# A change to a kernel

A Trainium2 kernel in Tile for eight cores. Each change is traced through the code before it is run; then its result is given, and at the end why.

## The inputs

From the reference program:

~~~python
D_MODEL = 1024
BATCH = 1
SEQ = 128
DEPTH = 2
DEC_BATCH = 1
DEC_SEQ = 512
PAST_LEN = 128
GRID_W = 64
N_HEADS = 8
HEAD_DIM = 64
W_ATT = N_HEADS * HEAD_DIM
NA_ROWS = 8
NA_COLS = 16
NA_SPAN = 2 * NA_COLS
ROPE_BASE = 10000.0
Q_BLOCK = 128
W_CONV = 512
CONV_K = 31
W_POOL = 512
POOL_WINDOWS = (2, 4, 8, 16)
POOL_GROUP = W_POOL // len(POOL_WINDOWS)
W_SGU = 512
SGU_GROUPS = 4
SGU_GROUP_W = W_SGU // SGU_GROUPS
SGU_CHUNK = 128
N_BRANCH = 4
BRANCH_W = 512
N_EXPERTS = 16
EC_CAPACITY = 2
D_EXPERT = 1024
EPS = 1e-6
NEG_INF = -1e30
IN_SIZES = (W_ATT, W_ATT, W_ATT, 2 * W_CONV, W_POOL, W_SGU, W_SGU, N_BRANCH * D_MODEL)
D_IN = sum(IN_SIZES)
IN_SPLITS = tuple(int(s) for s in np.cumsum(IN_SIZES)[:-1])
kernel_name = "hybrid_diffusion_parallel_mixer_step"
~~~

The reference program's inputs, by name, type and shape, before any split over the cores:

~~~text
x_prompt: bfloat16 [1, 128, 1024]
x_sample: bfloat16 [1, 512, 1024]
cache_k: bfloat16 [1, 2, 8, 128, 64]
cache_v: bfloat16 [1, 2, 8, 128, 64]
c: bfloat16 [1, 1024]
c_ctx: bfloat16 [1024]
w_ada: bfloat16 [2, 1024, 6144]
b_ada: bfloat16 [2, 6144]
norm1_g: bfloat16 [2, 1024]
w_in: bfloat16 [2, 1024, 8192]
rpb: bfloat16 [2, 8, 15, 31]
conv_w: bfloat16 [2, 31, 512]
conv_b: bfloat16 [2, 512]
conv_ln_g: bfloat16 [2, 512]
conv_ln_b: bfloat16 [2, 512]
pool_w: bfloat16 [2, 4, 128, 128]
pool_scale: bfloat16 [2, 512]
sgu_ln_g: bfloat16 [2, 512]
sgu_ln_b: bfloat16 [2, 512]
sgu_w: bfloat16 [2, 4, 128, 128]
sgu_b: bfloat16 [2, 4, 128]
w_branch: bfloat16 [2, 4, 512, 1024]
w_out: bfloat16 [2, 1024, 1024]
norm2_g: bfloat16 [2, 1024]
w_router: bfloat16 [2, 1024, 16]
w1: bfloat16 [2, 16, 1024, 1024]
w3: bfloat16 [2, 16, 1024, 1024]
w2: bfloat16 [2, 16, 1024, 1024]
final_g: bfloat16 [1024]
~~~

## The kernel

This version passes the check below. Parts that the changes do not touch are left out, as marked.

~~~python
from contextlib import ExitStack
import numpy as np
import ml_dtypes
from concourse import mybir, bass
BF = mybir.dt.bfloat16
HF = mybir.dt.float16
F32 = mybir.dt.float32
I32 = mybir.dt.int32
ACT = mybir.ActivationFunctionType
ALU = mybir.AluOpType
AX = mybir.AxisListType
RG = [list(range(8))]
SYNC = mybir.DependencyInfo(mybir.DependencyClass.Sync, mybir.DependencyReason.DATA)
ALL = ("core_a", "core_b", "hbm")
T = 640
L = 512
EPS = 1e-6
def input_shard_spec():
    return {
        "w1": (None, ALL, None, None), "w3": (None, ALL, None, None), "w2": (None, ALL, None, None),
        "w_ada": (None, None, ALL), "b_ada": (None, ALL),
        "cache_k": (None, None, ALL, None, None), "cache_v": (None, None, ALL, None, None),
        "rpb": (None, ALL, None, None),
        "conv_w": (None, None, ALL), "conv_b": (None, ALL), "conv_ln_g": (None, ALL), "conv_ln_b": (None, ALL),
        "pool_w": (None, ("core_a", "core_b"), None, "hbm"), "pool_scale": (None, ALL),
        "sgu_ln_g": (None, ALL), "sgu_ln_b": (None, ALL),
        "sgu_w": (None, ("core_a", "core_b"), None, None), "sgu_b": (None, ("core_a", "core_b"), None),
        "w_branch": (None, None, None, ALL), "w_out": (None, None, ALL),
    }
C_I, C_TRI, C_ONE, C_I2, C_PERM, C_BO, C_IOTA, C_VAL, C_NEG, C_OHR = 0, 128, 256, 384, 448, 512, 514, 578, 706, 834
C_OHP = 834 + 1024
C_BF = C_OHP + 256
H_I, H_COS, H_SIN = 0, 128, 640
C_HF = 640 + 512
D_I, D_M64, D_M16 = 0, 128, 129
D_THR, D_ROW = 130, 140
D_F32 = 140 + 256
def _tables():
# ... lines 39 to 81 left out
    pc = np.zeros((8, 128, 40), np.float32)
# ... lines 83 to 87 left out
    for g, w in enumerate((2, 4, 8, 16)):
        def full(n):
            tt = np.arange(n)
            lo = np.clip(tt - w // 2, 0, n - 1)
            hi = np.clip(tt + w - w // 2 - 1, 0, n - 1)
            cnt = hi - lo + 1
            B = ((tt[:, None] >= lo[None]) & (tt[:, None] <= hi[None])) / cnt[None].astype(np.float32)
            return B - np.eye(n)
        B = full(512)
# ... lines 97 to 104 left out
def kernel(tc, ins, outs):
    nc = tc.nc
    pid = nc.partition_id()
    V, S, P, PE, SY = nc.vector, nc.scalar, nc.gpsimd, nc.tensor, nc.sync
    with ExitStack() as es:
        E_ = mybir.EngineType
# ... lines 111 to 114 left out
        pq = es.enter_context(tc.psum_pool(name="pq", bufs=4))
# ... lines 116 to 118 left out
        def big():
            cnt[0] += 1
            return pb.tile([128, 1024], F32, name=f"b{cnt[0]}", tag="b")
        def small(shape=(128, 512), dt=F32):
            cnt[0] += 1
            return pq.tile(list(shape), dt, name=f"s{cnt[0]}", tag="s")
        def at(tag, shape, dt):
            cnt[0] += 1
            return ap.tile(list(shape), dt, name=f"{tag}_{cnt[0]}", tag=tag)
        def wt(tag, shape, dt):
            cnt[0] += 1
            return wk.tile(list(shape), dt, name=f"{tag}_{cnt[0]}", tag=tag)
        def ct(name, shape, dt):
            return cp.tile(list(shape), dt, name=name)
        tbn, tfn, pcn, bandn, thn = _tables()
        THd = nc.inline_tensor(thn, name="THd")
        TH_ = ct("THT", [128, C_HF], HF)
# ... lines 136 to 139 left out
        TB = ct("TB", [128, C_BF], BF)
        TF = ct("TF", [128, D_F32], F32)
        PC = ct("PC", [128, 40], F32)
        BD = ct("BD", [128, 768], HF)
        CC = ct("CC", [128, 2, 8], BF)
        WAs = []
        def load_ada(l):
            WA = wp.tile([128, 8, 768], BF, name=f"WA{l}", tag="w")
            SY.dma_start(out=WA[:], in_=ins["w_ada"][l].rearrange("(p k) n -> p k n", k=8))
            WAs.append(WA)
        SY.dma_start(out=CC[:, 0, :], in_=ins["c"][0, :].rearrange("(p k) -> p k", k=8))
        S.dma_start(out=CC[:, 1, :], in_=ins["c_ctx"][:].rearrange("(p k) -> p k", k=8))
        load_ada(0)
        S.dma_start(out=TB[:, 0:C_VAL], in_=TBd[:, 0:C_VAL])
        PK = ct("PK", [32, 128], BF)
        V.memset(PK[:], 0.0)
        S.dma_start(out=PK[0:12, :], in_=ins["b_ada"][:, :].rearrange("l (i p) -> (l i) p", p=128))
        S.dma_start(out=PK[12:20, :], in_=ins["norm1_g"][0].rearrange("(i p) -> i p", p=128))
        S.dma_start(out=TH_[:, 0:128], in_=THd[:, 0:128])
        X0 = wp.tile([128, 5, 1024], BF, name="X0", tag="w")
        for t in (4, 0, 1, 2, 3):
            (SY if t in (0, 2) else S).dma_start(out=X0[:, t, :], in_=ins["x_prompt"][0] if t == 4 else ins["x_sample"][0, t * 128:(t + 1) * 128, :])
        IB = TB[:, C_I:C_I + 128]
        IH = TH_[:, H_I:H_I + 128]
        ONE = TB[:, C_ONE:C_ONE + 128]
        IF = TF[:, D_I:D_I + 128]
        VEC = ct("VEC", [128, 44], F32)
# ... lines 167 to 171 left out
        def load_vec():
            P.dma_start(out=PK3[0:2, :], in_=ins["norm1_g"][:, bass.ds(pid * 128, 128)])
            P.dma_start(out=PK3[2:4, :], in_=ins["norm2_g"][:, bass.ds(pid * 128, 128)])
            P.dma_start(out=PK3[4:5, :], in_=ins["final_g"][bass.ds(pid * 128, 128)].unsqueeze(0))
            for i, nm in enumerate(("conv_b", "conv_ln_g", "conv_ln_b", "pool_scale")):
                P.dma_start(out=PK2[2 * i:2 * i + 2, :].rearrange("l (h c) -> l h c", h=2), in_=ins[nm][:, :].unsqueeze(1).to_broadcast([2, 2, 64]))
            P.dma_start(out=TF[:], in_=TFd[:, :])
            P.dma_start(out=PC[:], in_=PCd[bass.ds(pid, 1), :, :].rearrange("o p f -> (o p) f"))
        def prep_vec():
            ptr = small((128, 1024), BF)
            PE.transpose(ptr[:, 0:5], PK3[:, :], IB[0:5, 0:5])
            PE.transpose(ptr[:, 12:20], PK2[:, :], IB[0:8, 0:8])
            V.tensor_copy(VEC[:, 20:25], ptr[:, 0:5])
            V.tensor_copy(VEC[:, 32:40], ptr[:, 12:20])
            V.tensor_scalar(out=VEC[:, 40:44], in0=ptr[:, 14:18], scalar1=0.5, scalar2=None, op0=ALU.mult)
        ONEK = ct("ONEK", [128, 1], BF)
        V.memset(ONEK[:], 1.0 / 1024)
        NHALF = ct("NHALF", [128, 8], F32)
        V.memset(NHALF[:], -0.5)
        def powm(dst, x, eps):
            p_, n_ = x.shape
            V.tensor_scalar(out=x, in0=x, scalar1=eps, scalar2=None, op0=ALU.add)
            P.tensor_tensor(out=dst, in0=x, in1=NHALF[0:p_, 0:n_], op=ALU.pow)
        def warm(n):
            w = small()
            for i in range(n):
                PE.matmul(w[:], IB, TB[:, 0:512], start=True, stop=True)
        XG = ct("XG", [128, 8, 650], HF)
        OB = ct("OB", [128, 8, 2, 640], HF)
        MG = ct("MG", [128, 8, 640], HF)
        MD = [ct(f"MD{l}", [128, 8, 12], F32) for l in range(2)]
        SCG = ct("SCG", [112, 8, 12], F32)
        SVG = ct("SVG", [128, 8, 10], F32)
        KVG = ct("KVG", [128, 8, 128], BF)
        LGG = ct("LGG", [128, 8, 85], F32)
        SLG = ct("SLG", [128, 8, 10], F32)
        YL = ct("YL", [128, 8, 128], HF)
        YP = ct("YP", [32, 8, 128], HF)
        XT = ct("XT", [128, 640], F32)
# ... lines 211 to 213 left out
        semi = [0]
        def bc(dst, src, rep=None, rea=None, acq=None):
            s = cc.sems[semi[0]]
            semi[0] += 1
            if rep:
                inc = cc.remote_dma_broadcast_einops(dst, src, remote_sem=s, repeat=rep)
            else:
                inc = cc.remote_dma_broadcast_einops(dst, src, remote_sem=s, rearrange=rea)
            cc.wait_inc(s, inc, acquire=[dst])
        AG = "R p f -> S p R f"
        CF = ct("CF", [128, 2, 8], F32)
        V.tensor_copy(CF[:], CC[:])
        CT_ = ct("CT_", [128, 2, 8], F32)
        S.activation(CT_[:], CF[:], ACT.Tanh, scale=0.5)
        V.scalar_tensor_tensor(out=CT_[:], in0=CT_[:], scalar=1.0, in1=CF[:], op0=ALU.add, op1=ALU.mult)
        CS = ct("CS", [128, 8, 4], BF)
        V.tensor_scalar(out=CS[:, :, 0:2], in0=CT_[:].rearrange("p s k -> p k s"), scalar1=0.5, scalar2=None, op0=ALU.mult)
        V.scalar_tensor_tensor(out=CS[:, :, 2:4], in0=CT_[:].rearrange("p s k -> p k s"), scalar=0.5, in1=CS[:, :, 0:2], op0=ALU.mult, op1=ALU.subtract)
        SELF = [ct(f"SELF{l}", [128, 6, 2], F32) for l in range(2)]
        GS = [ct(f"GS{l}", [128, 2, 2], F32) for l in range(2)]
        def mods(l):
            mods_send(l, mods_mm(l))
        def mods_mm(l):
            pm = small()
            for i in range(6):
                for k in range(8):
                    PE.matmul(pm[:, 4 * i:4 * i + 4], WAs[l][:, k, 128 * i:128 * i + 128], CS[:, k, :], start=k == 0, stop=k == 7)
            return pm
        def mods_send(l, pm):
            ms = ct(f"ms{l}", [128, 6, 2], F32)
            pv = pm[:, 0:24].rearrange("p (i s) -> p i s", s=4)
            V.tensor_tensor(out=ms[:], in0=pv[:, :, 0:2], in1=VEC[:, 6 * l:6 * l + 6].unsqueeze(2).to_broadcast([128, 6, 2]), op=ALU.add)
            last = V.tensor_tensor(out=ms[:], in0=pv[:, :, 2:4], in1=ms[:], op=ALU.add)
            bc(MD[l][:], ms[:].rearrange("p i s -> p (i s)"), rep=AG)
            return last
        def mods_self(l):
            mv = MD[l][:].rearrange("p r f -> p (r f)").rearrange("p (j b s) -> p j s b", b=8, s=2)
            tmp = at("AS", [128, 6, 2, 8], F32)
            for s in range(2):
                V.tensor_tensor(out=tmp[:, :, s, :], in0=mv[:, :, s, :], in1=PC[:, 0:8].unsqueeze(1).to_broadcast([128, 6, 8]), op=ALU.mult)
            V.tensor_reduce(out=SELF[l][:], in_=tmp[:], axis=AX.X, op=ALU.add)
            for nn, (jj, col) in enumerate(((1, 20 + l), (4, 22 + l))):
                V.tensor_scalar(out=GS[l][:, nn, :], in0=SELF[l][:, jj, :], scalar1=1.0, scalar2=VEC[:, col:col + 1], op0=ALU.add, op1=ALU.mult)
            V.tensor_scalar(out=SELF[l][:, 2, :], in0=SELF[l][:, 2, :], scalar1=0.5, scalar2=None, op0=ALU.mult)
        def mcol(l, j, k, s):
            i = (j * 8 + k) * 2 + s
            return MD[l][:].rearrange("p r f -> p (r f)")[:, i:i + 1]
        hist = []
        def paced(dma, depth=2, after=None):
            if len(hist) >= depth:
                tc.add_manual_dep(dma.ins, hist[-depth].ins.name, SYNC, reason="pace")
            if after is not None:
                tc.add_manual_dep(dma.ins, after.ins.name, SYNC, reason="window")
            hist.append(dma)
            return dma
        EW = {}
        def load_expert(nm, l, e, after=None):
            t = wp.tile([128, 8, 1024], BF, name=f"{nm}_{l}_{e}", tag="w")
            for q in range(4):
                paced(SY.dma_start(out=t[:, 2 * q:2 * q + 2], in_=ins[nm][l, e, 256 * q:256 * q + 256].rearrange("(k p) f -> p k f", p=128)), after=after)
            EW[nm, l, e] = t
        WINT = ct("WINT", [128, 8, 1152], BF)
        WBT = ct("WBT", [128, 2, 8, 128], BF)
        WOT = ct("WOT", [128, 8, 128], BF)
        W = WINT
        WSEG = ((384, 1536), (320, 1536), (64, 2048), (128, 3072), (0, 0), (192, 512), (256, 1024), (448, 3584))
        def load_win(l, which, after=None, pace=True):
            wv = ins["w_in"][l].rearrange("(k p) c -> p k c", p=128)
            def f(d):
                if pace:
                    paced(d, after=after)
                elif after is not None:
                    tc.add_manual_dep(d.ins, after.ins.name, SYNC, reason="window")
# ... lines 287 to 294 left out
        def load_wbo(l, after=None):
            for hf, sl, n in ((0, 0, 1), (1, 0, 2), (0, 1, 0), (1, 1, 3)):
                paced(SY.dma_start(out=WBT[hf * 64:hf * 64 + 64, sl, :, :], in_=ins["w_branch"][l, n].rearrange("(r c) d -> c r d", c=64)), after=after)
            paced(SY.dma_start(out=WOT[:], in_=ins["w_out"][l].rearrange("(k p) d -> p k d", p=128)), after=after)
        SM = {}
        def load_small(l, part):
            d = SM.setdefault(l, {})
            def ld(nm, shape, src, dt=BF):
                t = ct(f"{nm}{l}", shape, dt)
                SY.dma_start(out=t[:], in_=src)
                d[nm] = t
            if part == 0:
                t = ct(f"cw{l}", [31, 2, 64], BF)
                SY.dma_start(out=t[:], in_=ins["conv_w"][l].unsqueeze(1).to_broadcast([31, 2, 64]))
                d["cw"] = t
                ld("ck", [128, 64], ins["cache_k"][0, l, 0])
                ld("sgw", [128, 128], ins["sgu_w"][l, 0])
                ld("wr", [128, 8, 16], ins["w_router"][l].rearrange("(k p) e -> p k e", p=128))
                ld("wro", [128, 16], ins["w_router"][l, bass.ds(pid * 128, 128), :])
                return
            t = ct(f"lr{l}", [128, 265], BF)
            base = scr[l, 0:1]
            SY.dma_start(out=t[:], in_=bass.AP(tensor=base.tensor, offset=base.offset, ap=[[31, 8], [1, 16], [1, 265]]))
            d["lr"] = t
            ld("pw", [128, 64], ins["pool_w"][l, 0])
            ld("cv", [128, 64], ins["cache_v"][0, l, 0])
            ld("sgb", [1, 128], ins["sgu_b"][l, 0:1, :])
            t = ct(f"rows{l}", [128, 2, 64], BF)
            SY.dma_start(out=t[:, 0, :], in_=ins["sgu_ln_g"][l].partition_broadcast(128))
            SY.dma_start(out=t[:, 1, :], in_=ins["sgu_ln_b"][l].partition_broadcast(128))
            d["rows"] = t
        def prep_pe(l):
# ... lines 327 to 329 left out
            PE.transpose(pt[0:64, 0:128], d["ck"][:], IB)
            PE.transpose(pt[:, 128:256], d["sgw"][:], IB)
            tp = ct(f"tp{l}", [128, 34], BF)
            V.memset(tp[:], 0.0)
# ... lines 334 to 344 left out
        BIAS = ct("bias", [128, 4, 8, 32], BF)
        def build17(l):
            tp = SM[l]["tp"]
            for s in range(2):
                P.tensor_tensor(out=W17[:, :, s * 64:s * 64 + 64], in0=tp[:, (1 - s):(1 - s) + 33:2].unsqueeze(2).to_broadcast([128, 17, 64]),
                                in1=TB[:, C_I2:C_I2 + 64].unsqueeze(1).to_broadcast([128, 17, 64]), op=ALU.mult)
        def build_bias(l, V=V):
            lr = SM[l]["lr"]
            for n, off in enumerate((0, -8, -8, -16)):
                lv = lr[:, off + 16:off + 16 + 248]
                lv = bass.AP(tensor=lv.tensor, offset=lv.offset, ap=[lv.ap[0], [31, 8], [1, 32]])
                V.tensor_tensor(out=BIAS[:, n], in0=lv, in1=TB[:, C_VAL + 32 * n:C_VAL + 32 * n + 32].unsqueeze(1).to_broadcast([128, 8, 32]), op=ALU.mult)
                V.tensor_tensor(out=BIAS[:, n], in0=BIAS[:, n], in1=TB[:, C_NEG + 32 * n:C_NEG + 32 * n + 32].unsqueeze(1).to_broadcast([128, 8, 32]), op=ALU.add)
        scr = nc.dram_tensor("rpbpad", [2, 512], BF, kind="Internal")
        ZR = at("XR", [2, 512], BF)
# ... lines 360 to 372 left out
        XN0 = wp.tile([128, 5, 1024], HF, name="XN0", tag="w")
        r0 = ct("r0", [128, 5], F32)
        V.tensor_scalar(out=ss0[:], in0=ss0[:], scalar1=1.0 / 1024, scalar2=None, op0=ALU.mult)
        powm(r0[:], ss0[:], EPS)
        load_win(0, 5, after=ms_i, pace=False)
        SY.dma_start(out=ZR[:, 16:481], in_=ins["rpb"][:, 0].rearrange("l a b -> l (a b)"))
        load_small(0, 0)
        SY.dma_start(out=TH_[0:64, 128:C_HF], in_=THd[0:64, 128:C_HF])
        SY.dma_start(out=BD[:], in_=BDd[bass.ds(pid // 2, 1), :, :].rearrange("o p f -> (o p) f"))
        SY.dma_start(out=TB[:, C_VAL:C_OHR], in_=TBd[:, C_VAL:C_OHR])
        SY.dma_start(out=scr[:, :], in_=ZR[:])
        XO = at("UQ", [128, 5, 128], BF)
        SY.dma_start(out=XO[:, 0:4, :], in_=ins["x_sample"][0, :, bass.ds(pid * 128, 128)].rearrange("(t p) d -> p t d", p=128))
        SY.dma_start(out=XO[:, 4, :], in_=ins["x_prompt"][0, :, bass.ds(pid * 128, 128)])
        load_small(0, 1)
        load_win(0, 1)
        SY.dma_start(out=TB[0:16, C_OHR:C_BF], in_=TBd[0:16, C_OHR:C_BF])
        load_ada(1)
        load_wbo(0)
# ... lines 392 to 400 left out
        for s in range(2):
            V.scalar_tensor_tensor(out=GS0[:, :, s], in0=m1[:, :, s], scalar=1.0, in1=VEC[:, 12:20], op0=ALU.add, op1=ALU.mult)
        pa0 = big()
        def first_proj(k):
            PE.matmul(pa0[:, 0:512], W[:, k, 320:448], XG[:, k, 0:512], start=k == 0, stop=k == 7)
            PE.matmul(pa0[:, 512:640], W[:, k, 320:448], XG[:, k, 512:640], start=k == 0, stop=k == 7)
        for k in range(8):
            pt = small((128, 1024), HF)
# ... lines 409 to 412 left out
            if k % 2 == 0:
                V.tensor_scalar(out=XG[:, k, 0:512], in0=pt[:, 0:512], scalar1=GS0[:, k, 0:1], scalar2=mcol(0, 0, k, 0), op0=ALU.mult, op1=ALU.add)
                V.tensor_scalar(out=XG[:, k, 512:640], in0=pt[:, 512:640], scalar1=GS0[:, k, 1:2], scalar2=mcol(0, 0, k, 1), op0=ALU.mult, op1=ALU.add)
            else:
                S.activation(XG[:, k, 0:512], pt[:, 0:512], ACT.Identity, scale=GS0[:, k, 0:1], bias=mcol(0, 0, k, 0))
                S.activation(XG[:, k, 512:640], pt[:, 512:640], ACT.Identity, scale=GS0[:, k, 1:2], bias=mcol(0, 0, k, 1))
        for k in (5, 6, 7):
            first_proj(k)
        def startup_prep():
            prep_pe(0)
            prep_vec()
            build17(0)
            build_bias(0, P)
        load_expert("w1", 0, 0)
        def ssq_cols(out, x, eng=S):
            sq = at("tz", [128, 640], BF)
            S.activation(sq[:], x, ACT.Square)
            for t in range(5):
                PE.matmul(out[:, t:t + 1], sq[:, 128 * t:128 * t + 128], ONEK[:], start=True, stop=True)
        def hilo(dst, ps):
            d = dst[:, 640:650].bitcast(BF)
            V.tensor_copy(d[:, 0:5], ps[:, 0:5])
            V.tensor_tensor(out=d[:, 5:10], in0=ps[:, 0:5], in1=d[:, 0:5], op=ALU.subtract)
        def sumss(dst):
            t10 = wt("t10", [128, 10], F32)
            V.tensor_reduce(out=t10[:], in_=XG[:, :, 640:650].bitcast(BF).rearrange("p r t -> p t r"), axis=AX.X, op=ALU.add)
            return V.tensor_tensor(out=dst[:], in0=t10[:, 0:5], in1=t10[:, 5:10], op=ALU.add)
        def colbcast(dst, col, rows=128):
            PE.transpose(dst, col.to_broadcast([rows, 128]), IF[0:rows, 0:rows])
        def rstd(src, tag, dt=F32):
            o = at(tag, [128, 5], dt)
            powm(o[:], src[:], EPS)
            return o
        KG = 0.7978845608028654
        SPAN = (0, 8, 24, 32)
        SEG = ((0, 512), (512, 640))
        CT = {"a": (320, 0), "gu": (64, 1), "qg": (0, 2), "kv": (192, 3), "g0": (640, 4), "g1": (768, 5), "g2": (896, 6), "g3": (1024, 7)}
        E1 = {}
        def e1_pe():
            SH = at("SH", [128, 8, 2], HF)
            V.tensor_copy(SH[:], MD[1][:].rearrange("p r f -> p (r f)")[:, 0:16].rearrange("p (b s) -> p b s", s=2))
            pcc = small()
            for (w0, j) in list(CT.values())[:4]:
                for k in range(8):
                    PE.matmul(pcc[:, 2 * j:2 * j + 2], W[:, k, w0:w0 + 128], SH[:, k, :], start=k == 0, stop=k == 7)
            pcr = small()
            for s in range(2):
                for k in range(8):
                    PE.matmul(pcr[:, 64 * s:64 * s + 64], SH[:, k, s:s + 1].to_broadcast([128, 128]), W[:, k, 448:512], start=k == 0, stop=k == 7)
            E1["ps"] = (SH, pcc, pcr)
        def e1_evac():
            SH, pcc, pcr = E1["ps"]
            CCOL = at("CCOL", [128, 8, 2], F32)
            CHALF = at("CHALF", [128, 8, 2], F32)
            V.tensor_copy(CCOL[:, 0:4].rearrange("p j s -> p (j s)"), pcc[:, 0:8])
            V.tensor_scalar(out=CHALF[:, 0:4], in0=CCOL[:, 0:4], scalar1=0.5, scalar2=None, op0=ALU.mult)
            CROW = at("CROW", [128, 2, 64], F32)
            V.tensor_copy(CROW[:].rearrange("p s c -> p (s c)"), pcr[:, 0:128])
            E1["v"] = (SH, CCOL, CHALF, CROW)
        PIECE = ((0, 256), (256, 512), (512, 640))
        TL = {}
# ... lines 474 to 507 left out
        for l in range(2):
            D = SM[l]
            CCOL = CHALF = CROW = rr = None
            if l == 1:
# ... lines 512 to 516 left out
                SH, CCOL, CHALF, CROW = E1["v"]
# ... lines 518 to 528 left out
            def bcast_r():
                pr = small((128, 1024), HF)
                for t in range(5):
                    PE.transpose(pr[:, 128 * t:128 * t + 128], rh[:, t:t + 1].to_broadcast([128, 128]), IH)
                S.copy(R1[:], pr[:, 0:640])
            def proj(name):
                w0, j = CT[name]
                p = big()
                for k in range(8):
                    PE.matmul(p[:, 0:512], W[:, k, w0:w0 + 128], XG[:, k, 0:512], start=k == 0, stop=k == 7)
                    PE.matmul(p[:, 512:640], W[:, k, w0:w0 + 128], XG[:, k, 512:640], start=k == 0, stop=k == 7)
                return p
            def scaled(p):
                if l == 0:
                    return p
                t = wt("pt", [128, 640], HF)
                V.tensor_tensor(out=t[:], in0=p[:, 0:640], in1=R1[:], op=ALU.mult)
                return t
            def segs(step=1, off=0):
                if l == 0:
                    return ((0, slice(off, 640, step), slice(0, 640 // step)),)
                return tuple((s, slice(a + off, b, step), slice(a // step, b // step)) for s, (a, b) in enumerate(SEG))
            def tanh_half(out, src, j, p0=0, p1=128, step=1, off=0):
                for s, i_, o_ in segs(step, off):
                    kw = {} if l == 0 else dict(bias=CHALF[p0:p1, j, s:s + 1])
                    S.activation(out[p0:p1, o_], src[p0:p1, i_], ACT.Tanh, scale=0.5, **kw)
# ... lines 555 to 570 left out
            Y = at("Y", [128, 352], HF)
            P.memset(Y[:], 0.0)
            AS = at("AS", [128, 320], HF)
            UQB = at("UT", [128, 640], HF)
            UT, QB = UQB, UQB[0:64, :]
            TH = at("TH", [128, 320], HF)
            GT = at("GT", [128, 4, 640], HF)
# ... lines 578 to 583 left out
            ZS = MG[:, 0, :].rearrange("p (t c) -> p t c", c=128)
            VS = MG[:, 1, :].bitcast(F32).rearrange("p (t c) -> p t c", c=64)
            VQ = MG[:, 2, :].bitcast(F32).rearrange("p (t c) -> p t c", c=64)
            def tok(t):
                pz = small()
                for k in range(8):
                    PE.matmul(pz[:, 0:192], XG[:, k, 128 * t:128 * t + 128], W[:, k, 448:640], start=k == 0, stop=k == 7)
                if l == 0:
                    V.tensor_copy(VS[:, t, :], pz[:, 0:64])
                    S.copy(ZS[:, t, :], pz[:, 64:192])
                else:
                    V.scalar_tensor_tensor(out=VS[:, t, :], in0=pz[:, 0:64], scalar=rr[:, t:t + 1], in1=CROW[:, t // 4, :], op0=ALU.mult, op1=ALU.add)
                    S.activation(ZS[:, t, :], pz[:, 64:192], ACT.Copy, scale=rr[:, t:t + 1])
            for t in range(3):
                tok(t)
            t_ = scaled(p)
            for hf in range(2):
                addc(S, AS, t_, 0, 64 * hf, 64 * hf + 64, 2, hf)
            t_ = scaled(pgu)
            tanh_half(TH, t_, 1, 0, 64, 2, 0)
            addc(V, UT, t_, 1, 64, 128)
            for t in range(3, 5):
                tok(t)
            S.activation(VQ, VS, ACT.Square)
            t_ = scaled(proj("qg"))
            tanh_half(TH, t_, 2, 64, 128, 2, 1)
            addc(S if l == 0 else V, UQB, t_, 2, 0, 64, mul=0.125)
            V.scalar_tensor_tensor(out=Y[:, 8:264], in0=TH[:, 0:256], scalar=1.0, in1=AS[:, 0:256], op0=ALU.add, op1=ALU.mult)
# ... lines 612 to 614 left out
            UQ = at("XR", [128, 640], F32)
            u = UT[64:128, :]
            uq = UQ[64:128, :]
            KB = MG[:, 4, :]
            pkv = proj("kv")
            KR = MG[0:64, 5, 0:512]
            QR = MG[0:64, 6, 0:512].rearrange("p (n r c) -> p n r c", r=8, c=16)
            QP = MG[0:64, 7, 0:512].rearrange("p (n r c) -> p n r c", r=8, c=16)
            VK = MG[:, 5:7, 0:512].rearrange("p a (b c) -> p a b c", c=256)
            def unperm(tl):
                return tl.rearrange("p n r c -> p r n c")[:, ::-1, :, ::-1]
            shq = "p (r n c) -> p r n c"
            S.copy(unperm(QP), QB[:, 0:512].rearrange(shq, r=8, n=4))
            t_ = scaled(pkv)
            if l == 1:
                addc(V, KB, t_, 3)
            V.scalar_tensor_tensor(out=VS, in0=VQ, scalar=1.0, in1=VS, op0=ALU.add, op1=ALU.mult)
            SV = at("SV", [128, 10], F32)
# ... lines 633 to 637 left out
            V.tensor_reduce(out=SV[:, 5:10], in_=VQ, axis=AX.X, op=ALU.add)
            V.tensor_scalar(out=SV[:], in0=SV[:], scalar1=1.0 / 512, scalar2=None, op0=ALU.mult)
            bc(SVG[:], SV[:], rep=AG)
            vv = KB[64:128, 0:512].rearrange("p (r c) -> p r c", c=64)
            for n in range(4):
                P.tensor_copy(VK[64:128, n // 2, n % 2].rearrange("p (r c) -> p r c", c=32), vv[:, :, SPAN[n]:SPAN[n] + 32])
            pc = small()
            pk, pqq = small(), small()
            for m in range(17):
                if m == 9:
                    PE.matmul(pqq[0:64, :], TB[0:64, C_PERM:C_PERM + 64], QB[:, 0:512], start=True, stop=True)
                    PE.matmul(pk[0:64, :], TB[0:64, C_PERM:C_PERM + 64], KB[0:64, 0:512], start=True, stop=True)
                PE.matmul(pc[:, 0:336], W17[:, m, :], Y[:, m:m + 336], start=m == 0, stop=m == 16)
            YC = at("YC", [128, 2, 336], HF)
            cb = VEC[:, 32 + l:33 + l]
            S.activation(YC[:, 0, :], pc[:, 0:336], ACT.Identity, bias=cb)
            S.activation(YC[:, 1, :].bitcast(BF), pc[:, 0:336], ACT.Square, bias=cb)
            COS, SIN = TH_[0:64, H_COS:H_COS + 512], TH_[0:64, H_SIN:H_SIN + 512]
            def rotary(src, ps_, dst):
                ta = at("acc", [64, 512], HF)
                tb_ = at("cn", [64, 512], HF)
                V.tensor_tensor(out=ta[:], in0=src, in1=COS, op=ALU.mult)
                V.tensor_tensor(out=tb_[:], in0=ps_[0:64, :], in1=SIN, op=ALU.mult)
                if dst is None:
                    V.tensor_tensor(out=KR, in0=ta[:], in1=tb_[:], op=ALU.add)
                else:
                    V.tensor_tensor(out=unperm(QR), in0=ta[:].rearrange(shq, r=8, n=4), in1=tb_[:].rearrange(shq, r=8, n=4), op=ALU.add)
            rotary(QB[:, 0:512], pqq, QR)
            rotary(KB[0:64, 0:512], pk, None)
            pd = big()
            for j in range(4):
                parts = [(j, 2 if j == 0 else (4 if j == 3 else 3))]
                if j > 0:
                    parts.append((j - 1, 0))
                if j < 3:
                    parts.append((j + 1, 1))
                for n_, (i, bsel) in enumerate(parts):
                    PE.matmul(pd[:, 128 * j:128 * j + 128], ZS[:, i, :], BD[:, 128 * bsel:128 * bsel + 128], start=n_ == 0, stop=n_ == len(parts) - 1)
            PE.matmul(pd[:, 512:640], ZS[:, 4, :], BD[:, 640:768], start=True, stop=True)
            DT = MG[:, 3, :]
            pvt = small((128, 1024), HF)
            PE.transpose(pvt[:, 512:576], KB[64:128, 512:640], IH[64:128, 64:128])
            for n in range(4):
                for ch in range(2):
                    g = n * 2 + ch
                    PE.transpose(pvt[:, 64 * g:64 * g + 64], VK[64:128, n // 2, n % 2, 128 * ch:128 * ch + 128], IH[64:128, 64:128])
            pst = small()
            for q in range(2):
                for ch in range(3):
                    o = q * 6 + ch * 2
                    PE.matmul(pst[0:112, o:o + 2], (YC[:, 0, :] if q == 0 else YC[:, 1, :].bitcast(BF))[:, 112 * ch:112 * ch + 112], TB[:, C_BO:C_BO + 2], start=True, stop=True)
            SC = at("SC", [112, 12], F32)
            V.tensor_copy(SC[:], pst[0:112, 0:12])
            bc(SCG[:], SC[:], rep=AG)
            S.copy(DT[:], pd[:, 0:640])
            VP = at("VP", [128, 640], HF)
            S.copy(VP[:, 0:576], pvt[:, 0:576])
            KV = at("KV", [128, 128], BF)
            V.tensor_copy(KV[:, 0:64], pvt[:, 512:576])
            if l == 0:
                px = small((128, 1024), BF)
                for t in range(5):
                    PE.transpose(px[:, 128 * t:128 * t + 128], XO[:, t, :], IB)
                S.copy(XT[:], px[:, 0:640])
            else:
                pcg = small()
                for (w0, j) in list(CT.values())[4:]:
                    for k in range(8):
                        PE.matmul(pcg[:, 2 * j:2 * j + 2], W[:, k, w0:w0 + 128], SH[:, k, :], start=k == 0, stop=k == 7)
                V.tensor_scalar(out=CHALF[:, 4:8].rearrange("p j s -> p (j s)"), in0=pcg[:, 8:16], scalar1=0.5, scalar2=None, op0=ALU.mult)
            gt_ = {}
            def gate_mm(n):
                gt_[n] = proj(f"g{n}")
            def gate_ev(n):
                tanh_half(GT[:, n, :], scaled(gt_[n]), 4 + n)
            st_ = {}
            def score(n):
                psc = small()
                if n < 4:
                    qr = QR[:, n].rearrange("p r c -> p (r c)")
                    PE.matmul(psc[:, 0:256], qr, KR.rearrange("p (r c) -> p r c", c=64)[:, :, SPAN[n]:SPAN[n] + 32], start=True, stop=False)
                    PE.matmul(psc[:, 0:256], IB, BIAS[:, n].rearrange("p a b -> p (a b)"), start=False, stop=True)
                    PE.matmul(psc[:, 256:384], QP[:, n].rearrange("p r c -> p (r c)"), D["ckt"][:], start=True, stop=True)
                else:
                    PE.matmul(psc[:, 0:128], QB[:, 512:640], KB[0:64, 512:640], start=True, stop=True)
                nk = 384 if n < 4 else 128
                V.tensor_reduce(out=SX[:, n:n + 1], in_=psc[:, 0:nk], axis=AX.X, op=ALU.max, negate=True)
                pe = at(("pe0", "pe1", "tz", "UQ", "pe4")[n], [128, nk], HF)
                S.activation(pe[:, 0:nk], psc[:, 0:nk], ACT.Exp, bias=SX[:, n:n + 1], accum_out=SX[:, 5 + n:6 + n])
                st_[n] = (nk, pe)
            def probs(n):
                nk, pe = st_[n]
                V.reciprocal(SX[:, 10 + n:11 + n], SX[:, 5 + n:6 + n])
                V.tensor_scalar(out=pe[:, 0:nk], in0=pe[:, 0:nk], scalar1=SX[:, 10 + n:11 + n], scalar2=None, op0=ALU.mult)
            def trans(n):
                nk, pe = st_[n]
                ptt = small((128, 1024), HF)
                for kk in range(nk // 128):
                    PE.transpose(ptt[:, 128 * kk:128 * kk + 128], pe[:, 128 * kk:128 * kk + 128], IH)
                PT = at("pt4", [128, 128], HF) if n == 4 else (wt("PT", [128, 384], HF) if n < 2 else MG[:, 4 * (n - 2), 0:384])
                S.copy(PT[:, 0:nk], ptt[:, 0:nk])
                st_[n] = (nk, PT)
            def pv(n):
                nk, PT = st_[n]
                po = small()
                vs = [VP[:, 128 * n:128 * n + 64], VP[:, 128 * n + 64:128 * n + 128], D["cv"][:]] if n < 4 else [VP[:, 512:576]]
                nkk = nk // 128
                for kk in range(nkk):
                    PE.matmul(po[0:64, 0:128], vs[kk], PT[:, 128 * kk:128 * kk + 128], start=kk == 0, stop=kk == nkk - 1)
                if n < 4:
                    ov = OPA[0:64, 0:512].rearrange("p (r n c) -> p n r c", r=8, n=4)[:, n, ::-1, ::-1]
                    V.tensor_copy(ov, po[0:64, 0:128].rearrange("p (r c) -> p r c", c=16))
                else:
                    V.tensor_copy(OPA[0:64, 512:640], po[0:64, 0:128])
            SX = at("SX", [128, 15], F32)
            OPA = at("OP", [128, 640], HF)
            pkt = small((128, 1024), HF)
            PE.transpose(pkt[:, 0:64], KB[0:64, 512:640], IH[0:64, 0:64])
            V.tensor_copy(KV[:, 64:128], pkt[:, 0:64])
            score(4)
            score(0)
            score(1)
            score(2)
            score(3)
            pp = big()
            PE.matmul(pp[64:128, 0:512], D["pw"][:], DT[:, 0:512], start=True, stop=True)
            PE.matmul(pp[64:128, 512:640], D["pw"][:], DT[:, 512:640], start=True, stop=True)
            gate_mm(0)
            S.activation(OPA[64:128, :], pp[64:128, 0:640], ACT.Copy, scale=VEC[64:128, 38 + l:39 + l])
            s2 = at("s2", [128, 10], F32)
            V.tensor_reduce(out=s2[:], in_=SVG[:].rearrange("p r f -> p f r"), axis=AX.X, op=ALU.add)
            v2 = at("v2", [128, 5], F32)
            V.tensor_tensor(out=v2[:], in0=s2[:, 0:5], in1=s2[:, 0:5], op=ALU.mult)
            V.tensor_tensor(out=v2[:], in0=s2[:, 5:10], in1=v2[:], op=ALU.subtract)
# ... lines 772 to 776 left out
            st = at("st", [112, 12], F32)
            V.tensor_reduce(out=st[:], in_=SCG[:].rearrange("p r f -> p f r"), axis=AX.X, op=ALU.add)
            va = at("va", [112, 6], F32)
            V.tensor_tensor(out=va[:], in0=st[:, 0:6], in1=st[:, 0:6], op=ALU.mult)
            V.tensor_tensor(out=va[:], in0=st[:, 6:12], in1=va[:], op=ALU.subtract)
            rsf = at("rsf", [112, 6], F32)
            powm(rsf[:], va[:], EPS)
            bc(OB[64:128, :, 0, :], OPA[64:128, :], rep=AG)
            bc(KVG[:], KV[:], rep=AG)
            for n in (4, 0, 1, 2, 3):
                probs(n)
            VH = MG[:, 2, :].rearrange("p (t b c) -> p t b c", b=2, c=64)[:, :, 0, :]
            for t in range(5):
                S.activation(VH[:, t, :], VS[:, t, :], ACT.Identity, scale=rv[:, t:t + 1], bias=nm[:, t:t + 1])
            rs = at("rs", [112, 12], HF)
            V.tensor_copy(rs[:, 0:6], rsf[:])
            V.tensor_tensor(out=rs[:, 6:12], in0=rsf[:], in1=st[:, 0:6], op=ALU.mult)
            for n in (4, 0, 1, 2, 3):
                trans(n)
            g0s = scaled(gt_[0])
            VG = at("VG", [128, 5, 64], HF)
            V.tensor_tensor(out=VG[:], in0=VH, in1=D["rows"][:, 0:1, :].to_broadcast([128, 5, 64]), op=ALU.mult)
            V.tensor_tensor(out=VG[:], in0=VG[:], in1=D["rows"][:, 1:2, :].to_broadcast([128, 5, 64]), op=ALU.add)
            pAB = big()
            pA, pB = pAB[:, 0:336], pAB[:, 512:848]
            for q, pt in ((0, pA), (1, pB)):
                for ch in range(3):
                    for s_ in range(2):
                        j = 6 * q + 2 * ch + s_
                        PE.matmul(pt[64 * s_:64 * s_ + 64, 112 * ch:112 * ch + 112], rs[:, j:j + 1].to_broadcast([112, 64]), IH[0:112, 0:112], start=True, stop=True)
            for n in (4, 0, 1, 2, 3):
                pv(n)
            tanh_half(GT[:, 0, :], g0s, 4)
            bc(OB[0:64, :, 1, :], OPA[0:64, :], rep=AG)
            cn = at("cn", [128, 336], F32)
            V.tensor_tensor(out=cn[:], in0=YC[:, 0, :], in1=pA, op=ALU.mult)
            V.tensor_tensor(out=cn[:], in0=cn[:], in1=pB, op=ALU.subtract)
            V.tensor_scalar(out=cn[:], in0=cn[:], scalar1=VEC[:, 40 + l:41 + l], scalar2=VEC[:, 42 + l:43 + l], op0=ALU.mult, op1=ALU.add)
# ... lines 815 to 818 left out
            OC = at("OC", [128, 320], HF)
            V.scalar_tensor_tensor(out=OC[:, 0:256], in0=tz[:, 0:256], scalar=1.0, in1=cn[:, 0:256], op0=ALU.add, op1=ALU.mult)
            V.scalar_tensor_tensor(out=OC[:, 256:320], in0=tz[:, 272:336], scalar=1.0, in1=cn[:, 272:336], op0=ALU.add, op1=ALU.mult)
            for s in range(2):
                bc(OB[0:64, :, 0, 320 * s:320 * s + 320], OC[64 * s:64 * s + 64, :], rep=AG)
            V.scalar_tensor_tensor(out=u, in0=uq, scalar=1.0, in1=u, op0=ALU.add, op1=ALU.mult)
            pmx = [small(), small()]
            for t in range(5):
                dst = pmx[t // 4][64:128, 128 * (t % 4):128 * (t % 4) + 128]
                PE.matmul(dst, VG[:, t, :], D["sgt"][:], start=True, stop=False)
                PE.matmul(dst, ONE[0:1, 0:64], D["sgb"][:], start=False, stop=True)
            gate_mm(1)
            OS = at("UQ", [128, 640], HF)
            for i, (a, b) in enumerate(SEG):
                os_i = V.scalar_tensor_tensor(out=OS[64:128, a:b], in0=UT[64:128, a:b], scalar=0.5, in1=pmx[i][64:128, 0:b - a], op0=ALU.mult, op1=ALU.mult)
            bc(OB[64:128, :, 1, :], OS[64:128, :], rep=AG)
            if l == 0:
                load_expert("w3", 0, 0, after=os_i)
                mods_self(0)
            gate_ev(1)
            gate_mm(2)
            gate_ev(2)
            gate_mm(3)
            gate_ev(3)
            MM = at("VP", [128, 640], HF)
            HALF = ((0, 384), (384, 640))
            for h, (t0, t1) in enumerate(HALF):
                n_ = t1 - t0
                if h == 0:
                    blo, bhi = big(), big()
                    pts = ((blo[:, 0:n_], bhi[:, 0:n_]), (blo[:, 512:512 + n_], bhi[:, 512:512 + n_]))
                else:
# ... lines 851 to 853 left out
                T = [T4[:, i, 0:n_] for i in range(4)]
                for sl in range(2):
# ... lines 856 to 866 left out
                    for hf in range(2):
                        i = 2 * sl + hf
                        V.scalar_tensor_tensor(out=T[i], in0=GT[:, (1, 2, 0, 3)[i], hs], scalar=1.0, in1=pts[sl][hf], op0=ALU.add, op1=ALU.mult)
                    V.tensor_tensor(out=T[2 * sl], in0=T[2 * sl], in1=T[2 * sl + 1], op=ALU.add)
                V.tensor_tensor(out=MM[:, hs], in0=T[0], in1=T[2], op=ALU.add)
                bc(MG[:, :, hs], MM[:, hs], rep=AG)
            psw = small()
            for k in range(8):
# ... lines 875 to 879 left out
            for st_i in range(2):
                PE.matmul(psw2[:, 16 * st_i:16 * st_i + 16], TF[0:2, D_ROW + 128 * st_i:D_ROW + 128 * st_i + 128], sw[:], start=True, stop=True)
            SW = at("SW", [128, 5, 16], F32)
            V.tensor_copy(SW[:, 0:4, :], psw2[:, 0:16].unsqueeze(1).to_broadcast([128, 4, 16]))
            V.tensor_copy(SW[:, 4, :], psw2[:, 16:32])
            XR = at("XR", [128, 640], F32)
            plg = [small(), small()]
            sq = at("tz", [128, 640], BF)
            LP = at("LP", [128, 85], F32)
            HS = at("UQ", [128, 640], HF)
# ... lines 890 to 933 left out
            AF = at("AF", [128, 5, 2], F32)
            V.reciprocal(lm[:], lm[:])
            V.tensor_tensor(out=AF[:], in0=lz[:, :, bass.ds(pid * 2, 2)], in1=lm[:].unsqueeze(2).to_broadcast([128, 5, 2]), op=ALU.mult)
            AN = at("AN", [128, 5], F32)
# ... lines 938 to 942 left out
            CN = at("CN", [128, 5, 2], F32)
            MK = at("MK", [128, 5, 2], BF)
# ... lines 945 to 976 left out
            SEL = at("OP", [128, 5, 2, 64], BF)
            sel_i = V.tensor_tensor(out=SEL[:].rearrange("p t e s -> p (t e) s"), in0=TB[:, C_IOTA:C_IOTA + 64].unsqueeze(1).to_broadcast([128, 10, 64]),
                                    in1=SLt[:].unsqueeze(2).to_broadcast([128, 10, 64]), op=ALU.is_equal)
            XS = at("GT", [128, 8, 2, 80], HF)
# ... lines 981 to 995 left out
            GG = {}
            ST = MG[:, :, 0:512]
            SP = MG[0:32, :, 512:640]
            def sel_t(g, eng=V):
                pr_ = big()
                for i in range(2):
                    r = 2 * g + i
                    PE.matmul(pr_[:, 512 * i:512 * i + 512], TB[0:16, C_OHR + 128 * r:C_OHR + 128 * r + 128], SLT[:, 0:512], start=True, stop=True)
                V.tensor_scalar(out=ST[:, 2 * g:2 * g + 2, :], in0=pr_[:].rearrange("p (r t) -> p r t", t=512), scalar1=TF[:, D_M64:D_M64 + 1], scalar2=None, op0=ALU.is_equal)
            def sel_p():
                pr2 = big()
                for r in range(8):
                    PE.matmul(pr2[0:32, 128 * r:128 * r + 128], TB[0:16, C_OHP + 32 * r:C_OHP + 32 * r + 32], SLT[:, 512:640], start=True, stop=True)
                V.tensor_scalar(out=SP, in0=pr2[0:32, :].rearrange("p (r t) -> p r t", t=128), scalar1=TF[0:32, D_M16:D_M16 + 1], scalar2=None, op0=ALU.is_equal)
            def up(e, extra=()):
                W1, W3 = EW["w1", l, e], EW["w3", l, e]
                G = wt("G", [128, 8, 80], HF)
# ... lines 1013 to 1027 left out
            def down(e):
                W2, G = EW["w2", l, e], GG[e]
                YS = wt("YS", [80, 8, 128], HF)
# ... lines 1031 to 1041 left out
            SLC = at("SLC", [128, 5, 16], F32)
            V.tensor_copy(SLC[:].rearrange("p t (r e) -> p t r e", e=2), SLG[:].rearrange("p r (t e) -> p t r e", e=2))
            AH = at("AH", [128, 10, 2], BF)
# ... lines 1045 to 1048 left out
            GV = at("GV", [128, 2], F32)
# ... lines 1050 to 1057 left out
            SLT = at("SLT", [16, 640], BF)
# ... lines 1059 to 1090 left out
        FO = wp.tile([128, 5, 1024], BF, name="FO", tag="w")
        ob = OB[:].rearrange("p r a b -> p r (a b)")
        rf, rr, tn = at("r1", [128, 5], F32), at("rr", [128, 5], F32), at("t10f", [128, 10], F32)
        def stats(h):
            t0, t1 = PIECE[h]
            n, t = (t1 - t0) // 128, t0 // 128
            tq = tn[:, 4 * h:4 * h + 2 * n]
            V.tensor_reduce(out=tq, in_=ob[:, :, 320 * h + 128 * n:320 * h + 130 * n].bitcast(BF).rearrange("p r t -> p t r"), axis=AX.X, op=ALU.add)
            V.tensor_tensor(out=rf[:, t:t + n], in0=tq[:, 0:n], in1=tq[:, n:2 * n], op=ALU.add)
            powm(rr[:, t:t + n], rf[:, t:t + n], EPS)
        def emit(h):
            t0, t1 = PIECE[h]
            for t in range(t0 // 128, t1 // 128):
                o = 320 * h + 128 * t - t0
                V.tensor_scalar(out=FO[:, t, :].rearrange("p (r d) -> p r d", d=128), in0=ob[:, :, o:o + 128], scalar1=rr[:, t:t + 1], scalar2=None, op0=ALU.mult)
                dst = outs[0][0] if t == 4 else outs[1][0, 128 * t:128 * t + 128, :]
                SY.dma_start(out=dst, in_=FO[:, t, :])
# ... lines 1108 to 1114 left out
~~~

## The check

Each version is built for the chip and then run in the instruction-level simulator with its race detector on. The run must end, and the outputs must be finite and agree with the reference within bounds. A version can fail by a data race, a semaphore race, a deadlock, NaN or inf, wrong values, a read of memory that it has not written, or a refusal by the build. The simulator fills memory that was never written with NaN and refuses most reads of bytes that still belong to an earlier tile. Tile gives a tile its slot at its first write; tiles of one tag take their slots in the order in which the code first writes them, while other ready work may be reordered; a deadlock over slots is found when the kernel is built.

## Change 1, to the kernel above

~~~diff
--- before.py
+++ after.py
@@ -381,7 +381,7 @@
         SY.dma_start(out=BD[:], in_=BDd[bass.ds(pid // 2, 1), :, :].rearrange("o p f -> (o p) f"))
         SY.dma_start(out=TB[:, C_VAL:C_OHR], in_=TBd[:, C_VAL:C_OHR])
         SY.dma_start(out=scr[:, :], in_=ZR[:])
-        XO = at("UQ", [128, 5, 128], BF)
+        XO = at("SLT", [128, 5, 128], BF)
         SY.dma_start(out=XO[:, 0:4, :], in_=ins["x_sample"][0, :, bass.ds(pid * 128, 128)].rearrange("(t p) d -> p t d", p=128))
         SY.dma_start(out=XO[:, 4, :], in_=ins["x_prompt"][0, :, bass.ds(pid * 128, 128)])
         load_small(0, 1)
@@ -641,8 +641,7 @@
             vv = KB[64:128, 0:512].rearrange("p (r c) -> p r c", c=64)
             for n in range(4):
                 P.tensor_copy(VK[64:128, n // 2, n % 2].rearrange("p (r c) -> p r c", c=32), vv[:, :, SPAN[n]:SPAN[n] + 32])
-            pc = small()
-            pk, pqq = small(), small()
+            pqq, pc, pk = small(), small(), small()
             for m in range(17):
                 if m == 9:
                     PE.matmul(pqq[0:64, :], TB[0:64, C_PERM:C_PERM + 64], QB[:, 0:512], start=True, stop=True)
@@ -675,41 +674,13 @@
                     PE.matmul(pd[:, 128 * j:128 * j + 128], ZS[:, i, :], BD[:, 128 * bsel:128 * bsel + 128], start=n_ == 0, stop=n_ == len(parts) - 1)
             PE.matmul(pd[:, 512:640], ZS[:, 4, :], BD[:, 640:768], start=True, stop=True)
             DT = MG[:, 3, :]
+            SX = at("SX", [128, 15], F32)
             pvt = small((128, 1024), HF)
             PE.transpose(pvt[:, 512:576], KB[64:128, 512:640], IH[64:128, 64:128])
             for n in range(4):
                 for ch in range(2):
                     g = n * 2 + ch
                     PE.transpose(pvt[:, 64 * g:64 * g + 64], VK[64:128, n // 2, n % 2, 128 * ch:128 * ch + 128], IH[64:128, 64:128])
-            pst = small()
-            for q in range(2):
-                for ch in range(3):
-                    o = q * 6 + ch * 2
-                    PE.matmul(pst[0:112, o:o + 2], (YC[:, 0, :] if q == 0 else YC[:, 1, :].bitcast(BF))[:, 112 * ch:112 * ch + 112], TB[:, C_BO:C_BO + 2], start=True, stop=True)
-            SC = at("SC", [112, 12], F32)
-            V.tensor_copy(SC[:], pst[0:112, 0:12])
-            bc(SCG[:], SC[:], rep=AG)
-            S.copy(DT[:], pd[:, 0:640])
-            VP = at("VP", [128, 640], HF)
-            S.copy(VP[:, 0:576], pvt[:, 0:576])
-            KV = at("KV", [128, 128], BF)
-            V.tensor_copy(KV[:, 0:64], pvt[:, 512:576])
-            if l == 0:
-                px = small((128, 1024), BF)
-                for t in range(5):
-                    PE.transpose(px[:, 128 * t:128 * t + 128], XO[:, t, :], IB)
-                S.copy(XT[:], px[:, 0:640])
-            else:
-                pcg = small()
-                for (w0, j) in list(CT.values())[4:]:
-                    for k in range(8):
-                        PE.matmul(pcg[:, 2 * j:2 * j + 2], W[:, k, w0:w0 + 128], SH[:, k, :], start=k == 0, stop=k == 7)
-                V.tensor_scalar(out=CHALF[:, 4:8].rearrange("p j s -> p (j s)"), in0=pcg[:, 8:16], scalar1=0.5, scalar2=None, op0=ALU.mult)
-            gt_ = {}
-            def gate_mm(n):
-                gt_[n] = proj(f"g{n}")
-            def gate_ev(n):
-                tanh_half(GT[:, n, :], scaled(gt_[n]), 4 + n)
             st_ = {}
             def score(n):
                 psc = small()
@@ -725,6 +696,25 @@
                 pe = at(("pe0", "pe1", "tz", "UQ", "pe4")[n], [128, nk], HF)
                 S.activation(pe[:, 0:nk], psc[:, 0:nk], ACT.Exp, bias=SX[:, n:n + 1], accum_out=SX[:, 5 + n:6 + n])
                 st_[n] = (nk, pe)
+            score(4)
+            pst = small()
+            for q in range(2):
+                for ch in range(3):
+                    o = q * 6 + ch * 2
+                    PE.matmul(pst[0:112, o:o + 2], (YC[:, 0, :] if q == 0 else YC[:, 1, :].bitcast(BF))[:, 112 * ch:112 * ch + 112], TB[:, C_BO:C_BO + 2], start=True, stop=True)
+            SC = at("SC", [112, 12], F32)
+            V.tensor_copy(SC[:], pst[0:112, 0:12])
+            bc(SCG[:], SC[:], rep=AG)
+            VP = at("VP", [128, 640], HF)
+            S.copy(VP[:, 0:576], pvt[:, 0:576])
+            S.copy(DT[:], pd[:, 0:640])
+            KV = at("KV", [128, 128], BF)
+            V.tensor_copy(KV[:, 0:64], pvt[:, 512:576])
+            gt_ = {}
+            def gate_mm(n):
+                gt_[n] = proj(f"g{n}")
+            def gate_ev(n):
+                tanh_half(GT[:, n, :], scaled(gt_[n]), 4 + n)
             def probs(n):
                 nk, pe = st_[n]
                 V.reciprocal(SX[:, 10 + n:11 + n], SX[:, 5 + n:6 + n])
@@ -749,12 +739,10 @@
                     V.tensor_copy(ov, po[0:64, 0:128].rearrange("p (r c) -> p r c", c=16))
                 else:
                     V.tensor_copy(OPA[0:64, 512:640], po[0:64, 0:128])
-            SX = at("SX", [128, 15], F32)
             OPA = at("OP", [128, 640], HF)
             pkt = small((128, 1024), HF)
             PE.transpose(pkt[:, 0:64], KB[0:64, 512:640], IH[0:64, 0:64])
             V.tensor_copy(KV[:, 64:128], pkt[:, 0:64])
-            score(4)
             score(0)
             score(1)
             score(2)
@@ -762,7 +750,19 @@
             pp = big()
             PE.matmul(pp[64:128, 0:512], D["pw"][:], DT[:, 0:512], start=True, stop=True)
             PE.matmul(pp[64:128, 512:640], D["pw"][:], DT[:, 512:640], start=True, stop=True)
-            gate_mm(0)
+            if l == 0:
+                gate_mm(0)
+            else:
+                pcg = small()
+                w0 = CT["g0"][0]
+                gt_[0] = pg0 = big()
+                gcol = list(CT.values())[4:]
+                for k in range(8):
+                    PE.matmul(pg0[:, 0:512], W[:, k, w0:w0 + 128], XG[:, k, 0:512], start=k == 0, stop=k == 7)
+                    PE.matmul(pg0[:, 512:640], W[:, k, w0:w0 + 128], XG[:, k, 512:640], start=k == 0, stop=k == 7)
+                    v, j = gcol[k // 2]
+                    for k2 in range(4 * (k % 2), 4 * (k % 2) + 4):
+                        PE.matmul(pcg[:, 2 * j:2 * j + 2], W[:, k2, v:v + 128], SH[:, k2, :], start=k2 == 0, stop=k2 == 7)
             S.activation(OPA[64:128, :], pp[64:128, 0:640], ACT.Copy, scale=VEC[64:128, 38 + l:39 + l])
             s2 = at("s2", [128, 10], F32)
             V.tensor_reduce(out=s2[:], in_=SVG[:].rearrange("p r f -> p f r"), axis=AX.X, op=ALU.add)
@@ -793,6 +793,8 @@
             V.tensor_tensor(out=rs[:, 6:12], in0=rsf[:], in1=st[:, 0:6], op=ALU.mult)
             for n in (4, 0, 1, 2, 3):
                 trans(n)
+            if l == 1:
+                V.tensor_scalar(out=CHALF[:, 4:8].rearrange("p j s -> p (j s)"), in0=pcg[:, 8:16], scalar1=0.5, scalar2=None, op0=ALU.mult)
             g0s = scaled(gt_[0])
             VG = at("VG", [128, 5, 64], HF)
             V.tensor_tensor(out=VG[:], in0=VH, in1=D["rows"][:, 0:1, :].to_broadcast([128, 5, 64]), op=ALU.mult)
@@ -828,6 +830,11 @@
                 PE.matmul(dst, VG[:, t, :], D["sgt"][:], start=True, stop=False)
                 PE.matmul(dst, ONE[0:1, 0:64], D["sgb"][:], start=False, stop=True)
             gate_mm(1)
+            if l == 0:
+                px = small((128, 1024), BF)
+                for t in range(5):
+                    PE.transpose(px[:, 128 * t:128 * t + 128], XO[:, t, :], IB)
+                S.copy(XT[:], px[:, 0:640])
             OS = at("UQ", [128, 640], HF)
             for i, (a, b) in enumerate(SEG):
                 os_i = V.scalar_tensor_tensor(out=OS[64:128, a:b], in0=UT[64:128, a:b], scalar=0.5, in1=pmx[i][64:128, 0:b - a], op0=ALU.mult, op1=ALU.mult)
~~~

### Trace

1. The diff, hunk by hunk.
 - XO moves from tag "UQ" to tag "SLT"; its shape [128, 5, 128] BF stays.
 - `pqq, pc, pk = small(), small(), small()` changes the order of the calls on tag "s".
 - SX is created before pvt. `score(4)` moves ahead of pst. The VP copy goes before the DT copy. The px block and the layer-1 pcg block leave this place.
 - The old `SX = at(...)` and `score(4)` lines go.
 - At l == 1, `gate_mm(0)` becomes an open loop over a big tile pg0, with the pcg matmuls interleaved.
 - The CHALF[:, 4:8] evacuation goes after the `trans` loop.
 - px and the write of XT go after `gate_mm(1)`.

2. Space and tag of XO. XO takes 5 × 128 × 2 = 1280 bytes per partition. `SLT = at("SLT", [16, 640], BF)` takes 640 × 2 = 1280. The tag's maximum is unchanged, and the row count does not matter because a tile reserves its bytes on all 128 partitions. "UQ" still has OS at 1280 bytes, so it does not shrink either.

3. Could SLT be written over XO while px still needs it? XO is first written at startup by two DMAs. Its printed readers are the five transposes `PE.transpose(px[...], XO[:, t, :], IB)`. SLT is produced by the router part, after MM and MG, so its first write follows px in code order. Even with one slot, SLT waits only for the px transposes, which need nothing from SLT. The old tag would have been a trap: pe3 and OS share "UQ". XO under "UQ" would then have had a reader after pe3's first write. With "SLT", pe3 is the first printed user of "UQ" and OS follows its last reader, `trans(3)`. Closed.

4. Does the call order pqq, pc, pk matter? Slots go by first write: pc at m = 0, then pqq and pk at m = 9. That is the order of the passing code, and every name still holds its own data: rotary takes pqq for QB and pk for KB.

5. Tag "s", four slots, around the moved `score(4)`. First writes run pc, pqq, pk, pvt, psc4, pst, pkt, psc0 to psc3.
 - psc4 needs one release. pc is freed by the two YC activations, which wait only for the 17 matmuls; pqq and pk are freed by rotary's V multiplies.
 - pst needs another slot and YC. Rotary precedes it on V, and nothing in rotary waits for PE work after the perm matmuls.
 - pvt stays held until the VP copy on S and the KV copy on V. S runs YC, Exp of 4, VP, DT; V runs rotary, the maximum of 4, the SC copy, the KV copy. The Exp waits for the maximum, which waits for psc4; the SC copy waits for pst. pst can take pqq's, pk's or psc4's slot, none of which depends on pvt's release.
 No cycle closes.

6. Operands of the early `score(4)`. It reads QB[:, 512:640] and KB[0:64, 512:640]; both are read by the earlier perm matmuls and the pvt transpose in other columns or rows of the same data. At l == 1, `addc(V, KB, t_, 3)` precedes. At l == 0 the KB write lies in left-out lines, but the pvt transpose just before already reads KB[64:128, 512:640]. SX exists, and column 4 is written by the reduction before the Exp reads it as bias. SX[:, 9:10] comes from accum_out, and `probs(4)` is still later. Operands in PSUM are read by V and S only.

7. VP, DT and big tiles. pd is freed by the DT copy, which now follows VP on S. pp reads DT and comes later in code. pp is freed by the OPA copy, g0 by its scaling or tanh, so pAB and g1 find slots in the same sequence as before.

8. pg0 and pcg, run by hand. gcol is the last four of CT: (640, 4), (768, 5), (896, 6), (1024, 7).
 - k = 0: j = 4, k2 0 to 3, start at 0. k = 1: j = 4, k2 4 to 7, stop at 7.
 - k = 4: j = 6, k2 0 to 3. k = 7: j = 7, k2 4 to 7, stop.
 Could a start clear an open group's bits? The Trainium skill on PSUM says that such a clear covers the whole bank on the written quadrants and leaves the data. Inside pcg each group ends before the next starts. pg0 has columns 0:512 and 512:640 in two other banks, each with one open group. Interleaving across banks does no harm. All eight k of pg0 and all eight k2 of each j are covered.

9. Is SH or W stale by then? SH comes from e1 and no other printed tile uses tag "SH". W columns 640:1152 are read by the gates g1 to g3 later anyway. The loop names v, j and w0 feed no closure that is printed: proj has its own w0.

10. The pcg slot is held from the gate loop until the CHALF operation. Between them are five ptt tiles, each freed by an S copy, with three slots left over. If an allocator cycled strictly, the fourth ptt would wait for CHALF on V; CHALF comes after the probs and rs work on V and needs only pcg's matmuls, not a ptt. rs waits on powm on P and on SCG, which was sent earlier. No deadlock on either reading.

11. CHALF before its readers? Its first consumer of columns 4 to 7 is `tanh_half(GT[:, 0, :], g0s, 4)`, after the pv loop. The new V line writes pcg[:, 8:16], which is 2·4 to 2·7 + 1, into 4:8. Closed by its position above `g0s = scaled(gt_[0])`.

12. px after `gate_mm(1)`. Live smalls are pmx[0], pmx[1], then px: three of four. px is freed by the S copy into XT, which waits for no V work on OS. Its shape is 640 of 1024 BF columns, one bank, transposes only. XT's readers: none printed between the old place and the new. Lines 772 to 776 and 815 to 818 are left out, and by the printed names around them they yield rv, nm and tz.

13. Remote writes. Could a peer's `bc(MG[:, :, hs], ...)` land in MG while this core reads it? A peer's MM needs this core's OB parts. score(4), DT and pvt's VK reads feed OPA or precede its producers on PE, so they stay upstream of the sends. px does not touch MG. The calls to `bc` keep their order SVG, SCG, OB, KVG, so each semaphore keeps its index.

14. Weighing. No fault was found. The riskiest new access is the late read of XO by px; it is closed by `XO = at("SLT", ...)`, whose next printed tile is written only in the router part. Second is pcg interleaved with pg0, closed by separate banks and by groups that end before the next start. The forecast is that the version passes, with left-out uses of tags as the remaining doubt.

Verdict before the run: it passes the check (chance of passing: 90 in 100).

### Result

The version passed the check.

## Why change 1 passed

A near version deadlocked:

~~~text
concourse.bass_interp.DeadlockException: Deadlock detected!
Tile UQ_58_696 (needed by I-697, InstActivation from kernel.py::697) is waiting for a slot of tag 'UQ' of pool 'act' (bufs=1); all of that tag's slots are held by UQ_4_277.
Tile s75_776 (needed by I-777, InstMatmult from kernel.py::726) is waiting for a slot of tag 's' of pool 'pq' (bufs=4); all of that tag's slots are held by s57_691, s69_760, s71_764, s73_770.
If the tiles on a line above must be live at the same time, raise bufs= for their tag or give some of them another tag.
[cut]
~~~

From that version to this one:

~~~diff
--- before.py
+++ after.py
@@ -382,5 +382,5 @@
         SY.dma_start(out=TB[:, C_VAL:C_OHR], in_=TBd[:, C_VAL:C_OHR])
         SY.dma_start(out=scr[:, :], in_=ZR[:])
-        XO = at("UQ", [128, 5, 128], BF)
+        XO = at("SLT", [128, 5, 128], BF)
         SY.dma_start(out=XO[:, 0:4, :], in_=ins["x_sample"][0, :, bass.ds(pid * 128, 128)].rearrange("(t p) d -> p t d", p=128))
         SY.dma_start(out=XO[:, 4, :], in_=ins["x_prompt"][0, :, bass.ds(pid * 128, 128)])
~~~

The riskiest edit is the px block's move. Before the change, `PE.transpose(px[:, 128 * t:128 * t + 128], XO[:, t, :], IB)` was written ahead of `score(3)`, so XO had its last reader before pe3 needed tag "UQ". Now px stands after `gate_mm(1)`, far behind `score(3)`. The line that keeps this right is `XO = at("SLT", [128, 5, 128], BF)`: the next printed tile of that tag, `SLT = at("SLT", [16, 640], BF)`, belongs to the router part, and px needs nothing from it.

The near version kept "UQ". Its message gives that tag `bufs=1`: `UQ_58_696`, needed by an InstActivation (the Exp of `score(3)`), waits for `UQ_4_277`, which is XO. Counting the names, s57 is likely psc of `score(3)`, held until that Exp reads it; s69, s71 and s73 are likely ptt of `trans(4)`, `trans(0)` and `trans(1)`, whose `S.copy` calls stand behind the Exp on the scalar engine, and s75 is ptt of `trans(2)`. The tensor engine therefore stops in the transposes and never reaches px, the only printed release of XO. The rule, from the message and the check's text: a tile waits at its first write for a slot of its tag, and one slot cannot serve pe3 while XO still has a reader ahead.

On a chip. No chip run of this version is shown, and a pass in the simulator leaves that open.

The trace in hindsight. The forecast was right. Step 3 decided it: XO under "UQ" "would then have had a reader after pe3's first write", which is the near version's deadlock, and SLT's first write follows px. Step 12 placed px with three of four "s" slots in use. Step 9 was false in one detail: by `CT` the gates g1 to g3 read W columns 768:1152, not 640:1152; columns 640:768 are those of g0, which the same loop reads for pg0, so its conclusion stands. The result settles the slot doubts of steps 5 and 10 for the build, and the left-out uses of tags that step 14 kept open. Step 7 rested on the unprinted declaration of the big-tile pool, and step 6 on the layer-0 write of KB, which lies in left-out lines.

To carry over. When a tile's last reader is moved later, list every tile of the same tag first written between the old place and the new; with one slot, any of them that the moved reader must come after closes a cycle.
